# A change to a kernel

A Trainium2 kernel in raw Bass. Each change is traced through the code before it is run; then its result is given, and at the end why.

## The inputs

From the reference program:

~~~python
D_MODEL = 1024
BATCH = 1
SEQ = 512
DEPTH = 2
HEAD_DIM = 64
N_GROUP_HEADS = 4
GROUP_WIDTH = N_GROUP_HEADS * HEAD_DIM
MIX_WIDTH = 4 * GROUP_WIDTH
MLA_Q_RANK = 256
MLA_KV_RANK = 128
MLA_NOPE = 64
MLA_ROPE = 32
MLA_V = 64
SWA_KV_HEADS = 2
SWA_WINDOW = 128
IDX_HEADS = 8
IDX_DIM = 32
DSA_TOPK = 256
FOX_HEADS = 4
D_FF = 4 * D_MODEL
ROPE_THETA = 10000.0
Q_BLOCK = 128
EPS = 1e-6
IN_SPLITS = (
    MLA_Q_RANK, MLA_KV_RANK, MLA_ROPE,
    GROUP_WIDTH, SWA_KV_HEADS * HEAD_DIM, SWA_KV_HEADS * HEAD_DIM,
    GROUP_WIDTH, GROUP_WIDTH, GROUP_WIDTH, IDX_HEADS * IDX_DIM, IDX_DIM, IDX_HEADS,
    GROUP_WIDTH, GROUP_WIDTH, GROUP_WIDTH, FOX_HEADS,
)
IN_WIDTH = sum(IN_SPLITS)
DEPTH_2 = 1
DN_HEADS = 8
DN_DK = 128
DN_DV = 128
DN_QK_WIDTH = DN_HEADS * DN_DK
DN_WIDTH = DN_HEADS * DN_DV
CONV_K = 4
CHUNK = 64
DIL_CONFIGS = ((128, 1), (512, 4), (2048, 16))
HEADS_PER_GROUP = 4
ATTN_HEADS = HEADS_PER_GROUP * len(DIL_CONFIGS)
ATTN_HEAD_DIM = 64
def setup_inputs(seed=0):
    out = dict(first_inputs(seed))
    for name, value in second_inputs(seed + 1).items():
        if name != "x":
            out[name + "_2"] = value
    return out
def setup_inputs(seed=0):
    import zlib
    import numpy as np
    out = dict(_drawn_inputs(seed))
    spreads = {}
    factors = {'mla_q_norm': 8.0,
     'mla_kv_norm': 5.834,
     'swa_sinks': 8.0,
     'fox_b_f': 2.816,
     'norm_w_2': 6.739,
     'ada_b_2': 7.878,
     'a_log_2': 2.984,
     'dn_norm_w_2': 8.0,
     'final_norm_w_2': 2.79}
    for name, (base, spread) in spreads.items():
        noise = np.random.default_rng([zlib.crc32(name.encode()), seed]).standard_normal(out[name].shape)
        drawn = base * np.exp(spread * noise) if base else spread * noise
        out[name] = __import__('jax').numpy.asarray(drawn.astype(out[name].dtype))
    for name, factor in factors.items():
        out[name] = (out[name] * factor).astype(out[name].dtype)
    return out
~~~

## The kernel

This version passes the check below. Parts that the changes do not touch are left out, as marked.

~~~python
import itertools
from contextlib import ExitStack, contextmanager
import numpy as np
import concourse.bass as bass
from concourse import mybir
F32 = mybir.dt.float32
F32R = mybir.dt.float32r
BF16 = mybir.dt.bfloat16
ACT = mybir.ActivationFunctionType
ALU = mybir.AluOpType
AX_X = mybir.AxisListType.X
P = 128
S = 512
# ... lines 14 to 34 left out
QA, KA, BQ, BK, CQ, CK, QI, KI, DQ, DK = 0, 4, 8, 10, 12, 14, 16, 18, 19, 21
N_TURNED = 23
N_ROTATED = DQ
MLA_DIM = 96
# ... lines 39 to 45 left out
        self.eng, self.sem, self.n = eng, sem, 0
# ... lines 47 to 51 left out
    for _ in range(n):
        pe.matmul(bank[:, 0:P], ident_half[:], ident_half[:], start=True, stop=True)
class WeightRing:
    def __init__(self, nc, ctx):
# ... lines 56 to 59 left out
        self.split = ctx.enter_context(nc.semaphore("weights_split"))
# ... lines 61 to 118 left out
        sems = [ctx.enter_context(nc.semaphore(n)) for n in names.split()]
        yield sems
        clear(nc, sems)
class Part:
    def __init__(self, nc, ctx):
        self.nc, self.ctx, self.block, self.made = nc, ctx, None, []
    def sems(self, prefix, names):
# ... lines 126 to 150 left out
def opening(part, nc, sb, psum, weights, x, operand, small, a):
# ... lines 152 to 167 left out
    with ExitStack() as ctx:
# ... lines 169 to 174 left out
        sems, block = part.sems("opening", TAIL_SEMS + " filled cleared masked formed gains_landed vectors_landed others_landed "
# ... lines 176 to 296 left out
TAIL_SEMS = ("gain_landed tile_done summed gated squared totalled rooted renormed squared_again rooted_again scaled turned "
             "high_rows low_rows tail_own")
class Norm:
    def __init__(self, psum, x, weights, ident, eps, small, work, operand, sems, again=None, ident_half=None):
        self.ident_half = ident_half
        self.SLOTS, self.TURNS = work.shape[1] - 1, 2
        self.psum, self.x, self.weights, self.ident, self.eps = psum, x, weights, ident, eps
# ... lines 304 to 366 left out
    def bank(self, t, b):
        return self.psum[:, 2 * (t % self.TURNS) + b, :].rearrange("p (k c) -> p k c", k=4)
    def turn(self, pe, t):
        pe.wait_ge(self.scaled, t + 1)
        if t >= self.TURNS:
            pe.wait_ge(self.high_rows, 2 * (t - 1))
            pe.wait_ge(self.low_rows, 2 * (t - 1))
        for b in range(2):
            for k in range(4):
                mm = pe.transpose(self.bank(t, b)[:, k, :], self.rows[:, t % self.SLOTS, (4 * b + k) * P:(4 * b + k + 1) * P],
                                  self.ident[:])
            mm.then_inc(self.turned, 1)
# ... lines 379 to 403 left out
        psum, weights = self.psum, self.weights
# ... lines 405 to 411 left out
        psum, weights = self.psum, self.weights
# ... lines 413 to 511 left out
def attention(block, psum, jobs, stores, ident, ident_half, probs, probs_t, stats, sems, besides=None, ready={},
              freed=None, turns_ready=(), values_ready=(), held=None, fill=None):
    (scored, found, shifted, powered, inverted, normed, turned, copied_act, copied_dve, valued, stored, stored_low,
     dve_own, besides_done, sink_shifted, sink_powered) = sems
# ... lines 516 to 519 left out
    TB, OUT = 4, 6
# ... lines 521 to 524 left out
    def _(pe):
# ... lines 526 to 540 left out
        def turn(p):
            for j in (2 * p, 2 * p + 1):
                pe.wait_ge(normed, j + 1)
                if p:
                    if split_copies and j % 2:
                        pe.wait_ge(copied_dve, p)
                    elif split_copies:
                        pe.wait_ge(copied_act, p)
                    else:
                        pe.wait_ge(copied_act, j - 1)
                for b in range(jobs[j].width // P):
                    mm = pe.transpose(psum[:, TB + j % 2, b * P:(b + 1) * P],
                                      probs[:, j % PB, b * P:(b + 1) * P], ident[:])
                mm.then_inc(turned, 1)
# ... lines 555 to 594 left out
        own = Chain(dve, dve_own)
# ... lines 596 to 714 left out
ATTENTION_SEMS = ("scored found shifted powered inverted normed turned copied_act copied_dve valued stored stored_low "
                  "dve_own besides_done sink_shifted sink_powered")
def product_by_tokens(pe, psum, bank, weights, lhs, n_items, chunks, written=None, k=0):
# ... lines 718 to 729 left out
def product_by_channels(pe, psum, banks, weights, pair, chunks, written=None, ready=(), between=None):
# ... lines 731 to 736 left out
        for h, bank in enumerate(banks):
# ... lines 738 to 756 left out
class OutputProducts:
# ... lines 758 to 760 left out
        self.per_half, self.weights, self.lhs, self.psum, self.x = per_half, weights, lhs, psum, x
# ... lines 762 to 792 left out
    def bank(self, c, t):
        return self.psum[:, 2 + t % 2 if c else t, :].rearrange("p (k c) -> p k c", k=4)
    def turn(self, pe, c, t):
        n = T * c + t
        pe.wait_ge(self.scaled, n + 1)
        if c:
            pe.wait_ge(self.low_rows, T if t < 2 else T + t - 1)
        for k in range(4):
            mm = pe.transpose(self.bank(c, t)[:, k, :], self.scaled_rows[:, n % self.SLOTS, k * P:(k + 1) * P], self.ident[:])
        mm.then_inc(self.turned, 1)
# ... lines 803 to 837 left out
        out, high = (self.operand[:, 4 * c:4 * c + 4, j, t * P:(t + 1) * P] for j in (1, 0))
# ... lines 839 to 928 left out
def layers(nc, psum, x, operand, weights, consts, vectors, plans, small, besides_last, a, first, opened, begin):
    ident, ones, causal, (ident_half, causal_half, window), gate_forms, eps = consts
    all_gains, all_sinks, all_forget_bias = vectors
    table_rows = nc.inline_tensor(tables(), name="position_tables")
    for l, (_, n_out, n_down) in enumerate(plans):
        lay = ExitStack()
        def sb(name, shape, ctx=lay, dtype=F32):
            return ctx.enter_context(nc.sbuf_tensor(f"{name}_{l}", shape, dtype))
# ... lines 937 to 940 left out
        with opened if l == 0 else ExitStack() as whole:
            layer = first if l == 0 else whole.enter_context(part(nc))
            with ExitStack() as mix:
# ... lines 944 to 953 left out
                with ExitStack() as ctx:
                    n_selected, held, scores_ready, turns_ready, values_ready, picked = front(
# ... lines 956 to 963 left out
                with ExitStack() as ctx:
# ... lines 965 to 967 left out
                    sems = layer.sems(f"mix_{l}", ATTENTION_SEMS)
                    scored, powered, stored_low = sems[0], sems[3], sems[11]
# ... lines 970 to 1031 left out
    def __init__(self, psum, weights, turned_x, hidden, n, work, start, sems, summed=None):
        self.summed = summed
        self.psum, self.weights, self.turned_x, self.hidden, self.n, self.start = psum, weights, turned_x, hidden, n, start
        flat = work[:].rearrange("p r d -> p (r d)").rearrange("p (b s) -> p b s", s=S)
        self.relu, self.square = flat[:, 0:self.B], flat[:, self.B:2 * self.B]
        self.rectified, self.squared, self.rounded, self.low = sems
# ... lines 1038 to 1079 left out
def mlp(part, prefix, output, psum, x, weights, operand, hidden, n, work, per_half, ident, ident_half, eps, small, gain_row,
# ... lines 1081 to 1089 left out
    sems, block, input_ready = part.sems(prefix, names), part.block, (output.low_rows, 2 * T)
    rectified_1, squared_1, high_1, low_1, summed_1, masked = sems[n_tail:n_tail + 6]
    rectified, squares_done, high, low, biases_landed, rows_ready, columns_ready, bias_own = sems[-8:]
# ... lines 1093 to 1096 left out
        _, masks = besides[0]
# ... lines 1098 to 1193 left out
ROPED = (KI, QI, QI + 1)
SWAPPED = (BK, BQ, BQ + 1, CQ, CQ + 1, CK, CK + 1)
PAIR_TILES = ((KI, BK), (QI, QI + 1), (BQ, BQ + 1), (CQ, CQ + 1), (CK, CK + 1), (DQ, DQ + 1), (DK, DK + 1))
PAIR_COLS = (("ki", "ki", "ki", "ki", "bk"), ("qi",), ("bq",), ("cq_",), ("ck_",), ("dq",), ("dk",))
TOKEN_COLS = dict(A=("cv", "w"), B=("cq", "ckv", "kr", "f"), C=("bv", "dv"))
# ... lines 1199 to 1205 stand in the diff
    ang = np.arange(S, dtype=np.float32)[:, None] * freq[None, :]
    cos, sin = np.cos(ang).astype(np.float32).T, np.sin(ang).astype(np.float32).T
    found = np.zeros((P, TABLE_W), np.float32)
    for i, (size, step) in enumerate(((64, 1), (32, 2))):
        for r in range(P):
# ... lines 1211 to 1218 stand in the diff
        return tuple(rows(win, k, kk, COL[n], COL[n] + SPLITS[n]) for n in names)
    items, ends = [], []
    for kind, which in FRONT:
        if kind == "pair":
            items += [part(PAIR_COLS[which], k, KD // 2) for k in (0, KD // 2)]
        elif kind == "tokens":
# ... lines 1225 to 1231 left out
FRONT_ORDER = (
    "dense dense dense rope dense dense rope dense "
    "dense burst dense burst dense burst pick dense burst pick dense burst pick dense burst pick "
    "dense pick pick dense pick pick dense pick dense latent dense latent latent pick dense latent pick dense latent pick dense latent "
    "pick dense latent pick dense latent pick dense turn_q pick pick dense turn_q pick dense dense").split()
PICKS = 4
def front(part, prefix, psum, weights, operand, turned, values, lat, gates, chosen, gains, forget_bias, gate_forms, small, ident, ident_half, causal,
          table, table_rows, latent_t, gate_work, best, select, begin=None):
    base = weights.taken
    order = FRONT_ORDER
    count, step_of = select
    HEADS, DIM, B = 8, 32, 6
# ... lines 1244 to 1250 stand in the diff
    flat_lat = lat[:].rearrange("p t c -> p (t c)")
    w0 = tok("w")
    n_ring = len(SWAPPED)
    KR_TMP = 2
    def rectified_row(j, w):
        i = j % B
        return gate_work[:, i, 0:w] if i < 3 else flat_lat[:, (i - 3) * S:(i - 3) * S + w]
    def q_tmp(h):
        return flat_lat[64:96, (h % 3) * S:(h % 3 + 1) * S]
    def keys_rope(h):
        return turned[64:96, KA + h, :]
# ... lines 1262 to 1277 stand in the diff
    def steps():
        slot, d = 0, 0
        for kind, which in FRONT:
            n = {"pair": 2, "uq": 1, "ukv": 1}.get(kind) or (2 if which == "A" else 4)
            for i in range(n):
                yield kind, which, i, i == n - 1, slot, d
                d += 1
            slot += {"pair": 1, "uq": 2, "ukv": 2, "tokens": 0}[kind]
    @block.sync
    def _(sp):
        if begin is not None:
            weights.send(sp, base + 1)
            sp.wait_ge(*begin[0])
        sp.dma_start(table[:], table_rows[:]).then_inc(table_landed, 16)
        def dense():
            n_swaps = 0
            for kind, which, i, last, slot, d in steps():
                weights.send(sp, base + d + 1)
                if kind == "pair" and last:
                    for h, tile in enumerate(PAIR_TILES[which]):
                        if tile in SWAPPED:
                            r, n_swaps = n_swaps, n_swaps + 1
                            sp.wait_ge(raw_stored, 2 * slot + h + 1)
                            if r >= 4:
                                sp.wait_ge(roped_pool, r - 3)
# ... lines 1303 to 1322 stand in the diff
                if kind == "pair":
                    if i == 0:
                        free(slot)
                    for h in range(2):
                        for kk in range(KD // 2):
                            k = i * (KD // 2) + kk
                            mm = product(pe, psum[:, 2 * (slot % 2) + h, :], [w[j][:, kk, h * P:(h + 1) * P] for j in (0, 1)],
                                         [operand[:, k, j, :] for j in (0, 1)], start=(k == 0), stop=(k == KD - 1))
# ... lines 1331 to 1337 stand in the diff
                        for t in range(T):
                            if k == 0 and which == "B":
                                pe.wait_ge(rectified, 3 * HEADS - T + t + 1)
                            tile = slice(t * P, (t + 1) * P)
                            mm = product(pe, psum[:, 4 + t, 0:width], [operand[:, k, j, tile] for j in (0, 1)],
                                         [w[j][:, kk, :] for j in (0, 1)], start=(k == 0), stop=(k == KD - 1))
                elif kind == "uq":
                    for s in range(2):
                        free(slot + s)
# ... lines 1347 to 1352 left out
                else:
                    for s in range(2):
                        free(slot + s)
                        for hh in range(2):
                            h = 2 * s + hh
                            product(pe, psum[0:MLA_NOPE, 2 * ((slot + s) % 2) + hh, :],
                                    [w[j][:, 0, P * h:P * h + MLA_NOPE] for j in (0, 1)],
                                    [latent_t[:, 2, j, :] for j in (0, 1)], start=True, stop=True)
                    pe.wait_ge(gate_read, 1)
                    by_head = [w[j][:, 0, :].rearrange("p (h a c) -> p h a c", h=4, a=2)[:, :, 1, :] for j in (0, 1)]
                    for t in range(T):
                        tile = slice(t * P, (t + 1) * P)
                        mm = product(pe, psum[:, 4 + t // 2, 256 * (t % 2):256 * (t % 2 + 1)],
# ... lines 1366 to 1380 stand in the diff
                if b == 0:
                    pe.wait_ge(roped_dve, len(ROPED))
                    pe.wait_ge(tokens_stored, T)
                for r in range(4):
                    if b:
                        pe.wait_ge(rectified, 4 * (b - 1) + r + 1)
                    pe.matmul(psum[:, 4 + r, 0:(t + 1) * P],
                              turned[DIM * r:DIM * (r + 1), QI + b % 2, t * P:(t + 1) * P],
                              turned[DIM * r:DIM * (r + 1), KI, 0:(t + 1) * P], start=True, stop=True).then_inc(scored, 1)
                yield
        def latent():
# ... lines 1392 to 1394 left out
            pe.wait_ge(scaled, 2 * T)
            for k in range(3):
                for t in range(T):
                    mm = pe.transpose(psum[:, 4 + k, t * P:(t + 1) * P], lat[:, t, k * P:(k + 1) * P], ident[:])
                mm.then_inc(turned_rows, 1)
            for t in range(T):
                mm = pe.transpose(psum[0:MLA_DIM, 7, t * P:(t + 1) * P], lat[:, t, QW + 64:QW + KW + 32], ident[:])
            mm.then_inc(turned_rows, 1)
            yield
            pe.wait_ge(repeated, 1)
            pe.wait_ge(low, 1)
# ... lines 1406 to 1429 stand in the diff
            for kind, which, i, last, slot, d in steps():
                if d < n_dense - 1:
                    weights.high(act, base + d)
                if last:
                    act.wait_ge(weights.items_done, base + d + 1)
                if kind == "pair" and last:
                    for h, tile in enumerate(PAIR_TILES[which]):
                        act.activation(turned[:, tile, :], psum[:, 2 * (slot % 2) + h, :], ACT.Copy).then_inc(raw_stored, 1)
                elif kind == "tokens" and last:
                    if which == "B":
                        act.wait_ge(weighed, 3 * HEADS)
                    for t in range(T if which != "C" else T // 2):
                        out = {"A": values[:, t, 0:264], "B": lat[:, t, :], "C": values[:, t, 264:V_MLA]}[which]
                        act.activation(out, psum[:, 4 + t, 0:out.shape[1]], ACT.Copy).then_inc(tokens_stored, 1)
                elif kind == "uq":
                    act.wait_ge(roped_pool, n_ring)
                    for h in range(4):
# ... lines 1447 to 1453 stand in the diff
                    for b in range(2):
                        act.activation(values[:, 2 * b:2 * b + 2, V_MLA:V_MLA + 256],
                                       psum[:, 4 + b, :].rearrange("p (t c) -> p t c", t=2), ACT.Copy).then_inc(values_stored, 1)
                yield
        def burst():
            for b in range(6):
                t = 1 + b // 2
                for r in range(4):
                    j = 4 * b + r
                    act.wait_ge(scored, j + 1)
                    if j >= B:
                        act.wait_ge(weighed, j - B + 1)
                    act.activation(rectified_row(j, (t + 1) * P), psum[:, 4 + r, 0:(t + 1) * P],
                                   ACT.Relu).then_inc(rectified, 1)
                yield
        def latent():
            act.wait_ge(tokens_stored, 2 * T)
            act.wait_ge(weighed, 3 * HEADS)
            for t in range(T):
                o = t * (QW + KW)
                act.activation(junk[:, o:o + QW], lat[:, t, 0:QW], ACT.Square, accum_out=ss[:, t:t + 1]).then_inc(squared, 1)
                act.activation(junk[:, o + QW:o + QW + KW], lat[:, t, QW:QW + KW], ACT.Square,
                               accum_out=ss[:, 4 + t:5 + t]).then_inc(squared, 1)
            yield
            act.wait_ge(mean_ready, 2)
            act.activation(root, ms, ACT.Sqrt).then_inc(root_ready, 1)
            yield
            yield
            for k in range(3):
# ... lines 1483 to 1489 stand in the diff
            act.activation(gate_work[:, 1, :], gate_work[:, 1, :], ACT.Exp, scale=-1.0).then_inc(gate_exp, 1)
            yield
            act.wait_ge(gate_arg, 1)
            act.activation(gate_work[:, 1, :], gate_work[:, 1, :], ACT.Ln).then_inc(gate_log, 1)
            yield
            yield
        held["act"] = dense()
        woven(order[:-1], "dense", dense=held["act"], burst=burst(), latent=latent())
    @block.vector
    def _(dve):
        own = Chain(dve, dve_own)
        def dense():
            for kind, which, i, last, slot, d in steps():
                if d < n_dense - 1:
                    weights.low(dve, base + d)
                if kind == "tokens" and which == "C" and last:
                    dve.wait_ge(weights.items_done, base + d + 1)
                    for t in range(T // 2, T):
# ... lines 1508 to 1526 stand in the diff
                t = 1 + b // 2
                w = (t + 1) * P
                for r in range(4):
                    j = 4 * b + r
                    h = j % HEADS
                    dve.wait_ge(rectified, j + 1)
                    before = causal[:, S - w:S] if h == 0 else chosen[:, t - 1, 0:w]
                    dve.scalar_tensor_tensor(out=chosen[:, t - 1, 0:w], in0=rectified_row(j, w),
                                             scalar=values[:, t, w0 + h:w0 + h + 1], in1=before, op0=ALU.mult,
                                             op1=ALU.add).then_inc(weighed, 1)
                    dve.wait_ge(weighed, j + 1)
                yield
# ... lines 1539 to 1545 left out
        def latent():
# ... lines 1547 to 1564 left out
            dve.wait_ge(gates_turned, 1)
            dve.tensor_scalar(gate_work[:, 0, :], psum[:, 4, :], forget_bias, None, ALU.add).then_inc(gate_read, 1)
            dve.wait_ge(gate_read, 1)
            dve.scalar_tensor_tensor(out=gate_work[:, 1, :], in0=gate_work[:, 0, :], scalar=-1.0,
                                     in1=gate_work[:, 0, :], op0=ALU.mult, op1=ALU.max).then_inc(gate_abs, 1)
            own(dve.memset(gate_work[:, 2, :], 1.0))
# ... lines 1571 to 1578 stand in the diff
                                         in1=gate_work[:, 1, :], op0=ALU.min, op1=ALU.subtract))
            own(dve.tensor_tensor_scan(gate_work[:, 1, :], gate_work[:, 2, :], gate_work[:, 0, :], 0.0,
                                       ALU.mult, ALU.add))
            for i in range(2):
                own(dve.tensor_scalar(gates[:, i, :], gate_work[:, 1, :], gate_forms[:, 2 * i:2 * i + 1],
                                      gate_forms[:, 2 * i + 1:2 * i + 2], ALU.mult, ALU.add))
            yield
        def turn_q():
# ... lines 1587 to 1605 stand in the diff
            pool.wait_ge(swapped[r % 4], 64 * (r // 4 + 1))
            own(pool.tensor_tensor(other, other, sin_64, ALU.mult))
            own(pool.tensor_tensor(x, x, cos_64, ALU.mult))
            if tile == BK:
                own(pool.tensor_tensor(turned[64:128, BK + 1, :], x[64:128], other[64:128], ALU.add))
                pool.tensor_tensor(x[0:64], x[0:64], other[0:64], ALU.add).then_inc(roped_pool, 1)
            else:
                pool.tensor_tensor(x, x, other, ALU.add).then_inc(roped_pool, 1)
        pool.wait_ge(tokens_stored, 2 * T)
# ... lines 1615 to 1628 stand in the diff
    scores_ready = {0: ((raw_stored, 2 * len(PAIR_TILES) + 8), (q_sined, 4), (roped_pool, n_ring + 1 + 2), (copied_bk, 32)),
                    T: ((roped_pool, n_ring + 1 + 4),)}
    turns_ready = ((tokens_stored, 2 * T + T // 2),)
    values_ready = ((stored_dve, T - T // 2), (values_stored, 2))
    return n_selected, held, scores_ready, turns_ready, values_ready, (selected, n_selected)
# ... lines 1634 to 1717 left out
def convolved_heads(nc, psum, weights, turned_x, q_t, k_t, v_t, k_tok, v_tok, decay, beta_t, tok_cols, last_decay, conv_cols,
                    head_vecs, ident, ident_half, work, end, keep):
    before, sums_of_taps, squares, soft, sigmoids, scratch = work
# ... lines 1721 to 1726 left out
    NB, ROWS, TB = 4, 6, (4, 5, 7)
    LAG, REDUCE, NSQ = 4, 5, 4
# ... lines 1729 to 1735 left out
    with stage(nc, "x_stored zeroed copied convolved activated turned evicted squared reduced row_own rows_read rows_exp rows_log "
# ... lines 1737 to 1747 left out
        def _(pe):
# ... lines 1749 to 1753 left out
            def turn(c):
                if c >= len(TB):
                    b = c - len(TB)
                    if b // H == 0:
                        pe.wait_ge(evicted, b + 1)
                    elif b // H == 1:
                        pe.wait_ge(reduced, b + 1)
                    else:
                        pe.wait_ge(evicted, b - H + 1)
                if c // H == 1:
                    pe.wait_ge(squared, c + 1)
                    src = squares[c % NSQ]
                else:
                    pe.wait_ge(activated, c + 1)
                    src = tiles[c]
                for t in range(T):
                    mm = pe.transpose(psum[:, TB[c % len(TB)], t * P:(t + 1) * P], src[:, t * P:(t + 1) * P], ident[:])
                mm.then_inc(turned, 1)
# ... lines 1772 to 1847 left out
        def _(dve):
# ... lines 1849 to 1899 left out
            def reduce(c):
                q, h = c // H, c % H
                out = sums[:, q].rearrange("p (t h) -> p t h", t=T)[:, :, h]
                if q:
                    dve.wait_ge(turned, c + 1)
                    src = psum[:, TB[c % len(TB)], :]
                else:
                    dve.wait_ge(squared, c + 1)
                    src = squares[c % NSQ]
# ... lines 1909 to 1930 left out
        def _(pool):
            pool.wait_ge(x_stored, 16)
            for c in range(2 * H):
                if c < H:
                    pool.wait_ge(evicted, c + 1)
                    src = tokens(k_tok, c)
                else:
                    pool.wait_ge(activated, c + 1)
                    src = by_token(tiles[c])
# ... lines 1940 to 1944 left out
def woven(order, held=None, **programs):
    for name in order:
        if name in programs:
            next(programs[name], None)
    for name, program in programs.items():
        if name != held:
            finish_woven(program)
def finish_woven(program):
    for _ in program:
# ... lines 1954 to 1958 left out
def delta_order():
    order = []
# ... lines 1961 to 1969 left out
def delta(nc, psum, weights, turned_x, spilled, staging, q_t, k_t, k_tok, v_tok, decay_rows, beta_t, tok_cols, last_decay,
# ... lines 1971 to 1981 left out
    order = delta_order()
# ... lines 1983 to 1988 left out
    def slot(i):
# ... lines 1990 to 1997 left out
    with stage(nc, "beta_out beta_in formed argued decayed exp_ready lower_ready attn_ready q_decayed blocks_out "
# ... lines 1999 to 2056 left out
            def dense():
                for p in range(pairs):
                    for m in range(KD):
                        if m % (KD // 2) == 0:
                            weights.send(sp, start + 2 * p + 2 * m // KD + 1)
                        if m == 3 and p:
                            spill(2 * p - 1)
                        if m == KD - 1:
                            spill(2 * p)
                        yield
                spill(2 * pairs - 1)
# ... lines 2068 to 2071 left out
        def _(pe):
            def form():
                for i in range(N):
                    t, g = i // G, i % G
                    tile = slice(t * P, (t + 1) * P)
                    bank = 3 * (i % 2)
# ... lines 2078 to 2174 left out
            def dense():
                for p in range(pairs):
                    for i in range(2):
                        w = weights.take(pe)
                        for h in range(2):
                            if i == 0 and p:
                                pe.wait_ge(evicted, 2 * (p - 1) + h + 1)
                            for kk in range(KD // 2):
                                k = i * (KD // 2) + kk
                                mm = product(pe, psum[:, DENSE + h, :], [w[j][:, kk, h * P:(h + 1) * P] for j in (0, 1)],
                                             [turned_x[:, k, j, :] for j in (0, 1)], start=(k == 0), stop=(k == KD - 1))
                                if kk == KD // 2 - 1:
                                    if h:
                                        weights.used(mm)
                                    elif i:
                                        mm.then_inc(chunk_done, 1)
                                if kk % 2:
                                    yield
            woven(order, form=form(), level=level(), scan=scan(), dense=dense())
        @block.scalar
        def _(act):
            def form():
                for i in range(N):
                    t, g = i // G, i % G
                    bank, dec = 3 * (i % 2), decs[i % 2]
# ... lines 2200 to 2210 left out
            def turn():
                act.wait_ge(inverted, 1)
                act.activation(matrix(inverse_t), matrix(inverse).rearrange("p r c -> p c r"), ACT.Copy).then_inc(inverse_turned, 1)
                yield
# ... lines 2215 to 2245 left out
            def dense():
                for p in range(pairs):
                    for m in range(KD):
                        if m % (KD // 2) == 0:
                            weights.high(act, start + 2 * p + 2 * m // KD)
                        if m == 1 and p:
                            act.wait_ge(weights.items_done, start + 2 * p)
                            evict(2 * p - 1)
                        if m == 3 * KD // 4:
                            act.wait_ge(chunk_done, p + 1)
                            evict(2 * p)
                        yield
                act.wait_ge(weights.items_done, start + 2 * pairs)
                evict(2 * pairs - 1)
            woven(order, form=form(), turn=turn(), level=level(), scan=scan(), dense=dense())
        @block.vector
        def _(dve):
# ... lines 2263 to 2265 left out
            def form():
                for i in range(N):
                    t, g = i // G, i % G
                    bank, dec = 3 * (i % 2), decs[i % 2]
# ... lines 2270 to 2340 left out
            def dense():
                for p in range(pairs):
                    for m in range(KD):
                        if m % (KD // 2) == 0:
                            weights.low(dve, start + 2 * p + 2 * m // KD)
                        yield
# ... lines 2347 to 2407 left out
def permuted(view, group):
# ... lines 2409 to 2427 left out
def second_part(nc, psum, x, turned_x, weights, consts, vectors, masks, plan, small, out, a):
# ... lines 2429 to 2431 left out
    _, n_conv, n_out, KB = plan
    n_conv += weights.taken
    with ExitStack() as all2:
        def sb(name, shape, ctx=all2, dtype=F32):
            return ctx.enter_context(nc.sbuf_tensor(name, shape, dtype))
# ... lines 2437 to 2455 left out
                                    (sb("before", [P, 3, S + 3], c2), sb("tap_sums", [P, 2, S], c2), [b[:, i, :] for b in (sb("squares", [P, 2, S], c2),
                                      x[:, 3, :].rearrange("p (i s) -> p i s", i=2)) for i in range(2)],
                                     sb("soft", [H, 2, S], c2), sb("sigmoids", [2 * H, S], c2)[:],
                                     (x[0:H, 0, :].rearrange("p (a s) -> p a s", a=2), x[0:H, 2, 0:4 * T], x[0:H, 1, 0:S],
                                      x[0:H, 1, S:2 * S])), n_conv, (x, x_kept))
# ... lines 2461 to 2497 left out
PROJECT_ORDER = ("dense dense gated dense gated dense gated dense gated dense gated dense gated dense gated dense gated dense gated "
                 "dense gated dense dense dense dense dense gated dense dense dense").split()
def projected_and_gated(part, psum, weights, operand, o_tok, z, y_pair, gate_a, junk, spilled, cols, ident, o_stats, v_t, q, k, v, C):
# ... lines 2501 to 2503 left out
    order = PROJECT_ORDER
    found = [(dst[:, c, :], c // 2) for dst in (v_t, q, k) for c in range(C)]
# ... lines 2506 to 2514 left out
        def dense():
            for d in range(2 * pairs):
                weights.send(sp, base + d + 1)
                if d == 12:
                    sp.wait_ge(turned, H)
                    sp.dma_start(gate_a, spilled[H:2 * H].rearrange("c p s -> p c s")).then_inc(gate_landed, 16)
                yield
        woven(order, dense=dense())
    @block.tensor
    def _(pe):
        def dense():
            for p in range(pairs):
                if p >= 2:
                    pe.wait_ge(stored, 2 * (p - 1))
                for i in range(2):
                    w = weights.take(pe)
                    for h in range(2):
                        for kk in range(KD // 2):
                            kc = i * (KD // 2) + kk
                            mm = product(pe, psum[:, 2 * (p % 2) + h, :], [w[j][:, kk, h * P:(h + 1) * P] for j in (0, 1)],
                                         [operand[:, kc, j, :] for j in (0, 1)], start=(kc == 0), stop=(kc == KD - 1))
                    weights.used(mm)
                    yield
# ... lines 2538 to 2563 left out
        woven(order, dense=dense(), gated=gated_steps())
    @block.scalar
    def _(act):
        def dense():
            for p in range(pairs):
                for i in range(2):
                    weights.high(act, base + 2 * p + i)
                    if i:
                        act.wait_ge(weights.items_done, base + 2 * p + 2)
                        if 2 * p == 2 * C:
                            act.wait_ge(o_squared, N_STATS)
                        for h in range(2):
                            dst, g = found[2 * p + h]
                            act.activation(in_order(dst, g), permuted(psum[:, 2 * (p % 2) + h, :], g),
                                           ACT.Copy).then_inc(stored, 1)
                    yield
# ... lines 2580 to 2612 left out
        woven(order, dense=dense(), gated=gated_steps())
    @block.vector
    def _(dve):
        own = Chain(dve, o_own)
        def dense():
            for d in range(2 * pairs):
                weights.low(dve, base + d)
                yield
# ... lines 2621 to 2644 left out
        woven(order, dense=dense(), gated=gated_steps())
    return stored, v_stored, low, gate_ready
def dilated_attention(part, ready, freed, psum, q, k, v, y, stats, C, window_incl, causal, residues, ident, ident_half, sb):
# ... lines 2648 to 2661 left out
    sems = part.sems("dilated", ATTENTION_SEMS)
# ... lines 2663 to 2665 left out
    scored, powered = sems[0], sems[3]
    return (scored, len(jobs)), (powered, len(jobs))
GATE_ORDER = "dense merge dense merge dense merge dense merge dense merge dense merge dense merge dense".split()
def gate_and_merge_weights(part, scores_done, powers_done, psum, weights, operand, gate_b, z, spilled_z, y, y_pair, stats, lse, top, pair, ident, C):
    base = weights.taken
    order = GATE_ORDER
    (z_landed, stored, logged, z_ready, weighted, turned, dve_own, summed_lse, powered, spread_done, weighed, high,
     low) = part.sems("merge", "z_landed stored logged z_ready weighted turned dve_own summed_lse powered spread_done "
# ... lines 2674 to 2682 left out
    def _(pe):
        def dense():
            for p in range(KD // 2):
                if p == 0:
                    pe.wait_ge(*powers_done)
                if p >= 2:
                    pe.wait_ge(stored, 2 * (p - 1))
                for i in range(2):
                    w = weights.take(pe)
                    for h in range(2):
                        for kk in range(KD // 2):
                            kc = i * (KD // 2) + kk
                            mm = product(pe, psum[:, 2 * (p % 2) + h, :], [w[j][:, kk, h * P:(h + 1) * P] for j in (0, 1)],
                                         [operand[:, kc, j, :] for j in (0, 1)], start=(kc == 0), stop=(kc == KD - 1))
                    weights.used(mm)
                    yield
        def merge():
            yield
            pe.wait_ge(dve_own, 1)
            for g in range(GROUPS):
                for b in range(T):
                    src = stats[:, 3, 16 * g + b:16 * g + b + 13:4]
# ... lines 2705 to 2725 left out
        woven(order, dense=dense(), merge=merge())
    @block.scalar
    def _(act):
        def dense():
            for p in range(KD // 2):
                for i in range(2):
                    weights.high(act, base + 2 * p + i)
                    if i:
                        act.wait_ge(weights.items_done, base + 2 * p + 2)
                        for h in range(2):
                            act.activation(gate_b[:, 2 * p + h, :], psum[:, 2 * (p % 2) + h, :],
                                           ACT.Sigmoid).then_inc(stored, 1)
                    yield
# ... lines 2739 to 2755 left out
        woven(order, dense=dense(), merge=merge())
    @block.vector
    def _(dve):
        own = Chain(dve, dve_own)
        def dense():
            for d in range(KD):
                weights.low(dve, base + d)
                yield
# ... lines 2764 to 2803 left out
        woven(order, dense=dense(), merge=merge())
# ... lines 2805 to 2814 left out
    sems = part.sems("last", TAIL_SEMS + " x_landed gate_taken merged_done high low out_landed")
    block = part.block
    x_landed, gate_taken, merged_done, high, low, out_landed = sems[-6:]
# ... lines 2818 to 2870 left out
def program(nc, a, out):
    with ExitStack() as ctx:
        def sb(name, shape, dtype=F32, ctx=ctx):
            return ctx.enter_context(nc.sbuf_tensor(name, shape, dtype))
        psum = ctx.enter_context(nc.psum_tensor("psum", [P, 8, 512], F32))
# ... lines 2876 to 2889 left out
        consts, vectors, vectors_2, begin = opening(first, nc, sb, psum, weights, x, operand, small, a)
# ... lines 2891 to 2918 left out
~~~

## The check

Each version is built for the chip and then run in the instruction-level simulator with its race detector on. The run must end, and the outputs must be finite and agree with the reference within bounds. A version can fail by a data race, a semaphore race, a deadlock, NaN or inf, wrong values, a read of memory that it has not written, or a refusal by the build. The simulator fills memory that was never written with NaN and refuses most reads of bytes that still belong to an earlier tile. The race detector takes semaphore waits and drains, with what follows from them, as order. Queue order serves between TensorE's matmuls and transposes, except in the row-tile case below; on another engine it does not order a compute instruction's write after an earlier compute instruction's read, whatever the distance. It also counts as data races, when nothing orders them, two engines on one PSUM bank and 32-partition quadrant, reads included; two matmuls from different row tiles of one tiling mode into one bank and quadrant; and two Pool instructions in which different Q7 cores both read or both write the same 16 partitions, the cores being counted from each operand's start partition. A wait on an engine's compute instruction covers its earlier compute instructions. Most reads of SBUF or PSUM bytes last written under another tensor's name are refused, padding included.

## Change 1, to the kernel above

~~~diff
--- before.py
+++ after.py
@@ -1199,7 +1199,7 @@
 LATENT_W = 420
 FRONT = ([("pair", 0), ("pair", 1)] + [("tokens", "A")] + [("pair", 2), ("pair", 3), ("pair", 4)] + [("tokens", "B")]
          + [("pair", 5), ("pair", 6), ("ukv", None), ("uq", None), ("tokens", "C")])
-TABLE_W = 4 * S + P
+TABLE_W = 4 * S
 def tables():
     half = 32
     freq = (1.0 / (ROPE_THETA ** (np.arange(half, dtype=np.float32) * np.float32(2.0) / 64))).astype(np.float32)
@@ -1211,8 +1211,6 @@
             f = step * (r % (size // 2))
             found[r, 2 * i * S:(2 * i + 1) * S] = cos[f]
             found[r, (2 * i + 1) * S:(2 * i + 2) * S] = sin[f] if r % size >= size // 2 else -sin[f]
-    for r in range(P):
-        found[r, 4 * S + (r ^ 16)] = 1.0
     return found
 def front_items(win, wuq, wukv):
     def part(names, k, kk):
@@ -1244,7 +1242,6 @@
     QW, KW = SPLITS["cq"], SPLITS["ckv"]
     ss, ms, root, rstd = (small[:, 8 * i:8 * i + 8] for i in range(4))
     cos_64, sin_64, cos_32, sin_32 = (table[:, i * S:(i + 1) * S] for i in range(4))
-    swap_32 = table[:, 4 * S:4 * S + P]
     ring = turned[:, QA:QA + 4, :]
     spread_f = gate_work[:, 2, :].rearrange("p (t c) -> p t c", t=T)
     junk = gate_work.rearrange("p i s -> p (i s)")
@@ -1262,16 +1259,20 @@
     def query_rope(h):
         return turned[64:96, QA + h, :]
     n_selected = min(count, PICKS * order.count("pick"))
-    names = ("table_landed raw_stored tokens_stored values_stored stored_dve swapped_0 swapped_1 swapped_2 swapped_3 roped_pool "
-             "roped_dve permuted scored rectified weighed selected squared mean_ready root_ready dve_own scaled turned_rows "
-             "kr_stored high low repeated gates_turned gate_read gate_abs gate_exp gate_arg gate_log kr_permuted kr_sined "
-             "q_permuted q_sined pool_own copied_bk")
+    names = ("table_landed raw_stored tokens_stored values_stored stored_dve swapped_0 swapped_1 swapped_2 swapped_3 "
+             "ki_swapped qi_swapped_0 qi_swapped_1 kr_swapped q_swapped_0 q_swapped_1 q_swapped_2 q_swapped_3 roped_pool "
+             "roped_dve scored rectified weighed selected squared mean_ready root_ready dve_own scaled turned_rows "
+             "kr_stored high low repeated gates_turned gate_read gate_abs gate_exp gate_arg gate_log kr_sined "
+             "q_sined pool_own copied_bk")
     sems, block, held = part.sems(prefix, names), part.block, {}
     (table_landed, raw_stored, tokens_stored, values_stored, stored_dve, swapped_0, swapped_1, swapped_2, swapped_3,
-     roped_pool, roped_dve, permuted, scored, rectified, weighed, selected, squared, mean_ready, root_ready, dve_own, scaled,
+     ki_swapped, qi_swapped_0, qi_swapped_1, kr_swapped, q_swapped_0, q_swapped_1, q_swapped_2, q_swapped_3,
+     roped_pool, roped_dve, scored, rectified, weighed, selected, squared, mean_ready, root_ready, dve_own, scaled,
      turned_rows, kr_stored, high, low, repeated, gates_turned, gate_read, gate_abs, gate_exp, gate_arg, gate_log,
-     kr_permuted, kr_sined, q_permuted, q_sined, pool_own, copied_bk) = sems
+     kr_sined, q_sined, pool_own, copied_bk) = sems
     swapped = (swapped_0, swapped_1, swapped_2, swapped_3)
+    index_swapped = (ki_swapped, qi_swapped_0, qi_swapped_1)
+    q_swapped = (q_swapped_0, q_swapped_1, q_swapped_2, q_swapped_3)
     n_dense = order.count("dense")
     held["high"] = lambda act: weights.high(act, base + n_dense - 1)
     held["low"] = lambda dve: weights.low(dve, base + n_dense - 1)
@@ -1303,20 +1304,46 @@
                             for b in range(4):
                                 sp.dma_start(ring[32 * b:32 * b + 32, r % 4, :],
                                              turned[32 * (b ^ 1):32 * (b ^ 1) + 32, tile, :]).then_inc(swapped[r % 4], 16)
+                        elif tile in ROPED:
+                            i = ROPED.index(tile)
+                            sp.wait_ge(raw_stored, 2 * slot + h + 1)
+                            for b in range(8):
+                                sp.dma_start(gate_work[16 * b:16 * b + 16, i, :],
+                                             turned[16 * (b ^ 1):16 * (b ^ 1) + 16, tile, :]).then_inc(index_swapped[i], 16)
                     if which == 3:
                         sp.wait_ge(roped_pool, 1)
                         sp.dma_start(turned[64:128, BK, :], turned[0:64, BK, :]).then_inc(copied_bk, 16)
                         sp.dma_start(turned[0:64, BK + 1, :], turned[64:128, BK + 1, :]).then_inc(copied_bk, 16)
                 yield
             sp.wait_ge(copied_bk, 32)
-        woven(order, dense=dense())
+        def swap_halves(dst, src, sem):
+            for b in range(2):
+                sp.dma_start(dst[16 * b:16 * b + 16], src[16 * (1 - b):16 * (1 - b) + 16]).then_inc(sem, 16)
+        def latent():
+            for _ in range(4):
+                yield
+            sp.wait_ge(kr_stored, 1)
+            sp.wait_ge(repeated, 1)
+            swap_halves(q_tmp(KR_TMP), keys_rope(0), kr_swapped)
+            for _ in range(4):
+                yield
+            for h in range(3):
+                sp.wait_ge(raw_stored, 2 * 9 + h + 1)
+                if h == KR_TMP:
+                    sp.wait_ge(roped_pool, n_ring + 1)
+                swap_halves(q_tmp(h), query_rope(h), q_swapped[h])
+            yield
+        def turn_q():
+            sp.wait_ge(raw_stored, 2 * 9 + 4)
+            sp.wait_ge(roped_pool, n_ring + 2)
+            swap_halves(q_tmp(3), query_rope(3), q_swapped[3])
+            yield
+        woven(order, dense=dense(), latent=latent(), turn_q=turn_q())
     @block.tensor
     def _(pe):
         def free(slot):
             if slot >= 2:
                 pe.wait_ge(raw_stored, 2 * (slot - 1))
-            if slot in (2, 3):
-                pe.wait_ge(roped_dve, 1 if slot == 2 else 3)
         def dense():
             for kind, which, i, last, slot, d in steps():
                 w = weights.take(pe)
@@ -1331,7 +1358,7 @@
                 elif kind == "tokens":
                     if i == 0 and which == "C":
                         pe.wait_ge(values_stored, 2)
-                        pe.wait_ge(kr_sined, 1)
+                        pe.wait_ge(kr_stored, 1)
                     per, width = w[0].shape[1], w[0].shape[2]
                     for kk in range(per):
                         k = i * per + kk
@@ -1366,15 +1393,6 @@
                                      [latent_t[:, 2, j, tile] for j in (0, 1)], by_head, start=True, stop=True)
                 weights.used(mm)
                 yield
-        def rope():
-            pe.wait_ge(table_landed, 16)
-            pe.wait_ge(raw_stored, 1)
-            pe.matmul(psum[:, 0, :], swap_32, turned[:, KI, :], start=True, stop=True).then_inc(permuted, 1)
-            yield
-            for h in range(2):
-                pe.wait_ge(raw_stored, 3 + h)
-                pe.matmul(psum[:, 2 + h, :], swap_32, turned[:, QI + h, :], start=True, stop=True).then_inc(permuted, 1)
-            yield
         def burst():
             for b in range(6):
                 t = 1 + b // 2
@@ -1406,24 +1424,12 @@
             for t in range(T):
                 mm = pe.transpose(psum[:, 4, t * P:(t + 1) * P], spread_f[:, t, :], ident[:])
             mm.then_inc(gates_turned, 1)
-            pe.wait_ge(kr_stored, 1)
-            pe.wait_ge(pool_own, 1)
-            pe.matmul(psum[0:MLA_DIM, 7, :], swap_32[0:MLA_DIM, 0:MLA_DIM], turned[0:MLA_DIM, KA, :], start=True,
-                      stop=True).then_inc(kr_permuted, 1)
             yield
             pe.wait_ge(low, 3)
             yield
             yield
-        def turn_q():
-            for s in range(2):
-                for hh in range(2):
-                    h = 2 * s + hh
-                    pe.wait_ge(raw_stored, 2 * 9 + h + 1)
-                    pe.matmul(psum[0:MLA_DIM, 2 * ((9 + s) % 2) + hh, :], swap_32[0:MLA_DIM, 0:MLA_DIM],
-                              turned[0:MLA_DIM, QA + h, :], start=True, stop=True).then_inc(q_permuted, 1)
-                yield
         held["pe"] = dense()
-        woven(order[:-1], "dense", dense=held["pe"], rope=rope(), burst=burst(), latent=latent(), turn_q=turn_q())
+        woven(order[:-1], "dense", dense=held["pe"], burst=burst(), latent=latent())
     @block.scalar
     def _(act):
         def dense():
@@ -1447,7 +1453,6 @@
                         act.activation(turned[0:MLA_DIM, QA + h, :],
                                        psum[0:MLA_DIM, 2 * ((slot + h // 2) % 2) + h % 2, :], ACT.Copy).then_inc(raw_stored, 1)
                 elif kind == "ukv":
-                    act.wait_ge(kr_permuted, 1)
                     for h in range(4):
                         act.activation(turned[0:MLA_NOPE, KA + h, :],
                                        psum[0:MLA_NOPE, 2 * ((slot + h // 2) % 2) + h % 2, :], ACT.Copy).then_inc(raw_stored, 1)
@@ -1483,7 +1488,6 @@
                 act.wait_ge(turned_rows, k + 1)
                 act.activation(latent_t[:, k, 0, :], psum[:, 4 + k, :], ACT.Copy, scale=gains[:, k:k + 1]).then_inc(high, 1)
             act.wait_ge(turned_rows, 4)
-            act.wait_ge(pool_own, 1)
             act.activation(keys_rope(0), psum[64:96, 7, :], ACT.Copy).then_inc(kr_stored, 1)
             yield
             act.wait_ge(gate_abs, 1)
@@ -1508,19 +1512,19 @@
                         dve.tensor_copy(values[:, t, 264:V_MLA], psum[:, 4 + t, 0:V_MLA - 264]).then_inc(stored_dve, 1)
                 yield
         def rope():
-            def turn(i, tile, bank):
+            def turn(i, tile):
                 x, tmp = turned[:, tile, :], gate_work[:, i, :]
-                dve.wait_ge(permuted, i + 1)
-                own(dve.tensor_tensor(tmp, psum[:, bank, :], sin_32, ALU.mult))
+                dve.wait_ge(index_swapped[i], 16 * 8)
+                own(dve.tensor_tensor(tmp, tmp, sin_32, ALU.mult))
                 own(dve.tensor_tensor(x, x, cos_32, ALU.mult))
                 dve.tensor_tensor(x, x, tmp, ALU.add).then_inc(roped_dve, 1)
             dve.wait_ge(table_landed, 16)
             if begin is not None:
                 begin[1](dve)
-            turn(0, KI, 0)
-            yield
-            turn(1, QI, 2)
-            turn(2, QI + 1, 3)
+            turn(0, KI)
+            yield
+            turn(1, QI)
+            turn(2, QI + 1)
             yield
         def burst():
             for b in range(6):
@@ -1571,8 +1575,8 @@
             yield
             dve.wait_ge(gate_exp, 1)
             dve.tensor_scalar(gate_work[:, 1, :], gate_work[:, 1, :], 1.0, None, ALU.add).then_inc(gate_arg, 1)
-            dve.wait_ge(kr_permuted, 1)
-            dve.tensor_tensor(q_tmp(KR_TMP), psum[64:96, 7, :], sin_32[64:96], ALU.mult).then_inc(kr_sined, 1)
+            dve.wait_ge(kr_swapped, 16 * 2)
+            dve.tensor_tensor(q_tmp(KR_TMP), q_tmp(KR_TMP), sin_32[64:96], ALU.mult).then_inc(kr_sined, 1)
             yield
             dve.wait_ge(gate_log, 1)
             own(dve.scalar_tensor_tensor(out=gate_work[:, 0, :], in0=gate_work[:, 0, :], scalar=0.0,
@@ -1587,19 +1591,14 @@
             for s in range(2):
                 for hh in range(2):
                     h = 2 * s + hh
-                    dve.wait_ge(q_permuted, h + 1)
-                    dve.wait_ge(roped_pool, n_ring + 1 + (1 if h == 3 else 0))
-                    dve.tensor_tensor(q_tmp(h), psum[64:96, 2 * ((9 + s) % 2) + hh, :], sin_32[64:96],
-                                      ALU.mult).then_inc(q_sined, 1)
+                    dve.wait_ge(q_swapped[h], 16 * 2)
+                    dve.tensor_tensor(q_tmp(h), q_tmp(h), sin_32[64:96], ALU.mult).then_inc(q_sined, 1)
                 yield
         held["dve"] = dense()
         woven(order[:-1], "dense", dense=held["dve"], rope=rope(), burst=burst(), pick=pick(), latent=latent(), turn_q=turn_q())
     @block.gpsimd
     def _(pool):
         own = Chain(pool, pool_own)
-        if begin is not None:
-            pool.wait_ge(*begin[0])
-        own(pool.memset(turned[0:64, KA, :], 0.0))
         pool.wait_ge(table_landed, 16)
         for r, tile in enumerate(SWAPPED):
             x, other = turned[:, tile, :], ring[:, r % 4, :]
@@ -1615,14 +1614,14 @@
         pool.wait_ge(squared, 2 * T)
         pool.tensor_copy(spread_f.rearrange("p t (h c) -> p t h c", h=4),
                          spread(lat[:, :, LATENT_W - 4:LATENT_W], 3, 32)).then_inc(repeated, 1)
-        pool.wait_ge(kr_permuted, 1)
+        pool.wait_ge(kr_swapped, 16 * 2)
         pool.wait_ge(kr_sined, 1)
         own(pool.tensor_tensor(keys_rope(0), keys_rope(0), cos_32[64:96], ALU.mult))
         for h in (1, 2, 3):
             own(pool.tensor_tensor(keys_rope(h), keys_rope(0), q_tmp(KR_TMP), ALU.add))
         pool.tensor_tensor(keys_rope(0), keys_rope(0), q_tmp(KR_TMP), ALU.add).then_inc(roped_pool, 1)
         for h in range(4):
-            pool.wait_ge(q_permuted, h + 1)
+            pool.wait_ge(q_swapped[h], 16 * 2)
             own(pool.tensor_tensor(query_rope(h), query_rope(h), cos_32[64:96], ALU.mult))
             pool.wait_ge(q_sined, h + 1)
             pool.tensor_tensor(query_rope(h), query_rope(h), q_tmp(h), ALU.add).then_inc(roped_pool, 1)
~~~

### Trace

1. Hunks in order.
- `TABLE_W` becomes 2048, and `swap_32` with its table columns goes.
- Names: `permuted`, `kr_permuted` and `q_permuted` go. `ki_swapped`, `qi_swapped_0/1`, `kr_swapped` and `q_swapped_0..3` come.
- SP dense gains 8 DMAs per ROPED tile into `gate_work`. SP gains `latent` and `turn_q` programs.
- PE loses the `roped_dve` waits in `free`, its rope, `turn_q` and the kr permutation in bank 7. Tokens C now waits on `kr_stored`.
- ACT loses the `kr_permuted` wait and a `pool_own` wait.
- DVE multiplies in place in `gate_work` and `q_tmp` instead of reading PSUM.
- Pool loses the KA memset with its begin wait, and waits on `kr_swapped` and `q_swapped[h]`.

2. Table. The sines and cosines fill 4*512 = 2048 columns. `cos_32` and `sin_32` end at 4*S, and no printed use of `swap_32` remains. Pool's lost `begin[0]` wait is covered by `table_landed`, whose DMA SP issues after its own `begin[0]` wait.

3. Names. The tuple's third line holds ki, qi_0, qi_1, kr and q_0..3, in the same order as the string; the rest also matches (`kr_sined q_sined pool_own copied_bk`).

4. ROPED swap. KI is h=0 of slot 0, so SP waits `raw_stored` 1. QI and QI+1 are slot 1, giving waits 3 and 4. Each `index_swapped[i]` receives 8*16 = 128, and DVE waits `16 * 8`. Block b takes 16*(b^1), which is the old r^16. Could SP's new wait at d=3 starve the ring? `weights.send(sp, base + d + 1)` comes before it, and ACT stores slot 1 on items up to d=3, whose sends precede. No cycle shows in the printed lines; the body of `send` is left out.

5. Is `gate_work` free for those DMAs? In the front its next writer after DVE's in-place multiply is ACT's `rectified_row`. That follows `scored`, whose first matmul follows `roped_dve` 3, after DVE's last read. What used the bytes before the front is not printed (`begin[1]` included), so nothing is claimed there.

6. PSUM frees. Slot 2 reuses banks 0 and 1 after `raw_stored` 2; slot 3 reuses banks 2 and 3 after 4. DVE and PE rope no longer touch those banks, so the dropped `roped_dve` waits guarded removed accesses. Bank 7: its reader is the `kr_stored` copy, and tokens C waits `kr_stored` 1.

7. kr chain. The destination `q_tmp(2)` is lat partitions 64 to 95. PE's reads of lat end before `turned_rows` 4, hence before `kr_stored`; Pool's read ends at `repeated`. SP waits on both. The two DMAs give 32, and DVE and Pool wait 32. Pool multiplies `keys_rope(0)` in place only after the DMA has read it. ACT's ukv copies write partitions 0 to 63, apart from it. The KA memset fed only the removed matmul, since ukv writes those partitions later.

8. Positions in `FRONT_ORDER`. Line one holds d0 to d5; line two d6 to d11. Line three: d12, d13, d14, d15, latent 1, d16, latents 2 and 3, d17, latent 4, d18, latent 5, d19, latent 6. Line four: d20, latent 7, d21, latent 8, d22, turn_q, d23, turn_q, d24, d25. That is 26 dense steps, matching FRONT's 2+2+2+2+2+2+4+2+2+1+1+4 = 26, and 8 latent steps. ukv is d20 and uq is d21.

9. SP `latent()` by hand. `next` 1 to 4 stop at the four yields of the first loop. `next` 5, after d18, leaves that loop, waits `kr_stored` and `repeated`, issues the kr swaps and stops at the second loop's first yield. `next` 6 stops at its second, `next` 7 at its third, `next` 8 (after d21) at its fourth. The `for h in range(3)` swaps therefore need `next` 9. The order has only 8 latents. The swaps of heads 0, 1 and 2 are thus emitted only by `finish_woven`, after every entry of `order`.

10. Question: does anything SP waits on before that point need those swaps? The first `turn_q` comes after d22 and emits `sp.wait_ge(raw_stored, 2 * 9 + 4)`. The increments are 14 from pairs, 4 from ukv and 4 from uq = 22, which ACT reaches at d21. Next is `sp.wait_ge(roped_pool, n_ring + 2)` with `n_ring` = len(SWAPPED) = 7, so 9.

11. Who brings `roped_pool` to 9? The ring loop gives 7. The final `keys_rope(0)` add gives 8. The ninth is head 0's add in `for h in range(4)`, behind `pool.wait_ge(q_swapped[h], 16 * 2)` with h = 0. The printed increments of `q_swapped[0]` come only from `swap_halves(q_tmp(h), query_rope(h), q_swapped[h])` in SP's latent, which step 9 places later in SP's own stream. SP waits for 9; Pool stays at 8 waiting for DMAs that SP has not issued. The cycle closes with two engines, independent of timing.

12. Could another engine break it? DVE's `turn_q` waits `q_swapped[0]` 32 as well, so it joins the stall. ACT and PE increment neither semaphore. The later sends (`d + 1` for d23 on) are also stuck behind SP.

13. Remaining places. The head 2 swap waits `roped_pool` 8, after Pool's last read of `q_tmp(2)`; head 3 shares that slot (3 % 3 = 0) with head 0 and waits 9, after head 0's add. Those guards fit the memory, but the head 3 guard is reached too early in the stream. The in-place DVE multiplies in `q_tmp` use SBUF operands on equal partitions 64 to 95, which is legal.

14. Weighing. The swap data, counts and PSUM reuse close. One thing unseen is `gate_work`'s earlier use. The wait of SP for `roped_pool` 9 ahead of head 0's swap is certain on every schedule, and nothing met before it is shown to fail. The forecast is a deadlock in layer 0's front.

Verdict before the run: it deadlocks (chance of passing: 3 in 100).

### Result

The version deadlocked.

~~~text
DeadlockException: Deadlock detected!
simulate(): machine quiescent with 31 timeline(s) still parked — deadlock:
  core 0 I-1824: parked on SemWait { wait: SyncWait { sync_type: semaphore, id: 150, ant_name: Some("front_0_q_swapped_0"), wait_mode: sem_ge_imm, wait_value: Some(32), wait_reg: None }, receive_overhead_ns: 7 }
  core 0 I-1921: parked on SemWait { wait: SyncWait { sync_type: semaphore, id: 150, ant_name: Some("front_0_q_swapped_0"), wait_mode: sem_ge_imm, wait_value: Some(32), wait_reg: None }, receive_overhead_ns: 35 }
[cut]
~~~

## Trying a fix

Steps 9 to 11 found it: both printed waits, `I-1824` and `I-1921`, want 32 on semaphore 150, `front_0_q_swapped_0`, head 0's swap. The repair tried issues heads 0 to 2 at SP's eighth `latent`, before `turn_q`; three yields after the kr swap do so.

~~~diff
--- before.py
+++ after.py
@@ -1326,5 +1326,5 @@
             sp.wait_ge(repeated, 1)
             swap_halves(q_tmp(KR_TMP), keys_rope(0), kr_swapped)
-            for _ in range(4):
+            for _ in range(3):
                 yield
             for h in range(3):
~~~

The eighth `latent` follows d21, and the item that the `raw_stored` waits 19 to 21 need has been sent by then. `roped_pool` 8 needs the kr chain, likely finished without item 22. Then `turn_q` waits for 9 with `q_swapped[0]` already issued, so head 0 can finish. The remaining risks are the left-out DVE `latent` lines, the earlier use of `gate_work`, and a race that the deadlock hid. The chain closes in the printed code, so a pass is more likely than not. Chance of passing: 77 in 100.

The patched version passed the check.

The run confirms that issuing the swaps of heads 0 to 2 at the eighth `latent` closes the deadlock; the patched version was not run on a chip. The patch cures the fault and takes back no part of the change. SP's send at d22 now stands behind the waits for `raw_stored` 21 and `roped_pool` 8. The forecast's "likely finished without item 22" was a guess at left-out lines; the pass bears out that `roped_pool` 8 is reached without SP's send at d22.

## Why change 1 failed

The deciding rule comes from the code: a wait must not stand, in one engine's stream, ahead of the instruction that its increment depends on. Before the change PE's `turn_q` made the permutations behind `raw_stored` alone, and the guard on head 3's slot stood in DVE's stream, after head 0's product.

A chip would hang too (not run): the Trainium skill's page "Debugging Trainium Hangs" lists unsatisfiable semaphore waits as a cause.

The trace in hindsight. The forecast before the run was right. Step 9 decided it, and steps 10 and 11 closed the cycle; all three hold.

Step 3 misplaces the new names: `ki_swapped` to `q_swapped_3` stand on the second line of the tuple, not the third. The order agrees with the string, so nothing turned on it.

Steps 4 and 5 rested partly on left-out lines, the body of `send` and the earlier use of `gate_work`. The patched version keeps both the ROPED swaps and the early sends, so its pass settles those for the simulator only. Step 13's guard on head 3 stands unchanged in the patched version; there it is safe because head 0's swap is issued before it.

To carry over. When work moves into a generator woven by a fixed order list, count its yields against its entries in that list. Then check that each DMA is emitted ahead of any wait on the same engine whose increment depends on it.
